# A change to a kernel

A Trainium2 kernel in raw Bass for eight cores. Each change is traced through the code before it is run; then its result is given, and at the end why.

## The inputs

From the reference program:

~~~python
D_MODEL = 1024
BATCH = 8
SEQ = 2048
DEPTH = 1
HEAD_DIM = 64
N_HEADS_A = 8
N_KV_A = 2
N_HEADS_B = 8
N_KV_B = 2
WIDTH_A = N_HEADS_A * HEAD_DIM
WIDTH_B = N_HEADS_B * HEAD_DIM
MIX_WIDTH = WIDTH_A + WIDTH_B
KV_A = N_KV_A * HEAD_DIM
KV_B = N_KV_B * HEAD_DIM
SPLIT_SIZES = (WIDTH_A, KV_A, KV_A, WIDTH_A, WIDTH_B, KV_B, KV_B, WIDTH_B)
IN_COLS = sum(SPLIT_SIZES)
Q_BLOCK = 128
WINDOW = 128
GRID_W = 64
ROPE_THETA = 10000.0
N_BUCKETS = 32
MAX_DISTANCE = 128
EPS = 1e-6
MASK_VALUE = -1e30
def setup_inputs(seed: int = 0) -> dict:
    key = jax.random.key(seed)
    ks = jax.random.split(key, 14)
    f32 = jnp.float32
    x = jax.random.normal(ks[0], (BATCH, SEQ, D_MODEL), f32)
    c = jax.random.normal(ks[1], (BATCH, D_MODEL), f32)
    w_ada = jax.random.normal(ks[2], (DEPTH, D_MODEL, 3 * D_MODEL), f32) * (0.3 * D_MODEL ** -0.5)
    b_ada = jax.random.normal(ks[3], (DEPTH, 3 * D_MODEL), f32) * 0.01
    g_pre = 1.0 + 0.05 * jax.random.normal(ks[4], (DEPTH, D_MODEL), f32)
    g_post = 1.0 + 0.05 * jax.random.normal(ks[5], (DEPTH, D_MODEL), f32)
    w_in = jax.random.normal(ks[6], (DEPTH, D_MODEL, IN_COLS), f32) * D_MODEL ** -0.5
    qn_a = 1.0 + 0.05 * jax.random.normal(ks[7], (DEPTH, HEAD_DIM), f32)
    kn_a = 1.0 + 0.05 * jax.random.normal(ks[8], (DEPTH, HEAD_DIM), f32)
    sink_b = jax.random.normal(ks[9], (DEPTH, N_HEADS_B), f32)
    w_out = jax.random.normal(ks[10], (DEPTH, MIX_WIDTH, D_MODEL), f32) * MIX_WIDTH ** -0.5
    rel_table = jax.random.normal(ks[11], (N_BUCKETS, N_HEADS_B), f32) * 0.5
    return {"x": x, "c": c, "w_ada": w_ada, "b_ada": b_ada, "g_pre": g_pre,
            "g_post": g_post, "w_in": w_in, "qn_a": qn_a, "kn_a": kn_a,
            "sink_b": sink_b, "w_out": w_out, "rel_table": rel_table}
~~~

## The kernel

This version passes the check below. Parts that the changes do not touch are left out, as marked.

~~~python
import contextlib
import numpy as np
import concourse.bass as bass
import concourse.mybir as mybir
from concourse.bass_utils import run_bass_kernel_spmd
F32 = mybir.dt.float32
BF16 = mybir.dt.bfloat16
AF = mybir.ActivationFunctionType
ALU = mybir.AluOpType
AX = mybir.AxisListType
S = 2048
D = 1024
NT = 16
KC = 8
EPS = 1e-6
N_CORES = 8
def _t5_bucket(rel):
    nb = 16
    max_exact = 8
    ret = (rel > 0).astype(np.int32) * nb
    n = np.abs(rel)
    nf = np.maximum(n, max_exact).astype(np.float32)
    large = max_exact + (np.log(nf / np.float32(max_exact)) / np.float32(np.log(128 / max_exact)) * np.float32(nb - max_exact)).astype(np.int32)
    large = np.minimum(large, nb - 1)
    return ret + np.where(n < max_exact, n, large)
def _constants():
# ... lines 27 to 34 left out
    rope = np.tile(np.concatenate([cos_a, cos_b, sin_a, sin_b], axis=1), (4, 1)).astype(np.float32)
# ... lines 36 to 46 left out
def build_program():
    nc = bass.Bass("TRN2", target_bir_lowering=False)
    def din(name, shape):
        return nc.dram_tensor(name, list(shape), F32, kind="ExternalInput").ap()
# ... lines 51 to 69 left out
    out_d = nc.dram_tensor("out", [S, D], F32, kind="ExternalOutput").ap()
    row_t = nc.dram_tensor("row", [8, 512], F32, kind="Internal")
    scr_t = nc.dram_tensor("scr", [8, 128, 512], F32, kind="Internal")
    scr_d = scr_t.ap()
    wada_v = wada_d.rearrange("c p (k n) -> c p k n", k=8)
    wcol_v = wcol_d.rearrange("c p (k n) -> c p k n", k=8)
    wout_v = wout_d.rearrange("(kc p) n -> p kc n", p=128)
    x_v = x_d.rearrange("(b p) d -> b p d", p=128)
    out_v = out_d.rearrange("(b p) d -> b p d", p=128)
    with contextlib.ExitStack() as stack:
        TOTAL_WORDS = 52880
        big = stack.enter_context(nc.sbuf_tensor("big", [128, TOTAL_WORDS], F32))
        psum = stack.enter_context(nc.psum_tensor("psum", [128, 8, 512], F32))
        def sem(name):
            return stack.enter_context(nc.semaphore(name))
        off = [0]
        def region(words):
            o = off[0]
            off[0] += words
            return o
# ... lines 90 to 103 left out
        def f32v(o, n, parts=slice(0, 128)):
            return big[parts, o:o + n]
        def bf16v(o, nwords, parts=slice(0, 128)):
            return big[parts, o:o + nwords].bitcast(BF16)
        hT = bf16v(o_hT, 8192).rearrange("p (k t) -> p k t", k=8)
        GT = bf16v(o_G, 8192).rearrange("p (k t) -> p k t", k=8)
        QKA = bf16v(o_QKA, 5120).rearrange("p (k t) -> p k t", k=5)
        QB = bf16v(o_QB, 4096).rearrange("p (k t) -> p k t", k=4)
        KB = bf16v(o_KB, 1024)
        V = bf16v(o_V, 2048).rearrange("p (b d) -> p b d", b=16)
        BT = f32v(o_BT, 3072).rearrange("p (h j) -> p h j", h=8)
        GG = f32v(o_GG, 1024)
        Wqkv = bf16v(o_W, 3584).rearrange("p (k n) -> p k n", k=8)
        wslot = [bf16v(o_W + i * 512, 512).rearrange("p (k n) -> p k n", k=8) for i in range(12)]
        woslot = [bf16v(o_W + i * 512, 512) for i in range(12)]
        wgate = bf16v(o_W + 7 * 512, 2048).rearrange("p (k n) -> p k n", k=8)
        grow = big[0:1, o_W + 2560:o_W + 3584]
        SLOT_KB, SLOT_QB, SLOT_GB = 7, (8, 9, 10, 11), (0, 1, 2, 3)
        SLOT_GA = (4, 5, 6, 4)
        SLOT_WO = (0, 1, 2, 3, 5, 6, 7, 8)
        sm = [o_SM]
        def small(words):
            o = sm[0]
            sm[0] += words
            return o
        cbf = bf16v(small(192), 192)
        ident_bf, sel_q, sel_k = cbf[:, 0:128], cbf[:, 128:256], cbf[:, 256:384]
        ones_bf = bf16v(small(32), 32)
# ... lines 132 to 144 left out
        ropec = f32v(small(192), 192)
        sinkb = f32v(small(8), 8)
        nsink = f32v(small(8), 8)
        nm = f32v(small(128), 128)
        den = f32v(small(128), 128)
        es = f32v(small(128), 128)
# ... lines 151 to 154 left out
        NXT = len(xt)
# ... lines 156 to 169 left out
        PT = [bf16v(o_A + i * 512, 512).rearrange("p (u q) -> p u q", u=2) for i in range(4)]
        Os = f32v(o_A + 2048, 512)
        Rs = f32v(o_A + 2560, 512)
        etmp = [f32v(o_A + 3072 + i * 512, 512) for i in range(2)]
        xg = [f32v(o_X + i * 512, 512) for i in range(2)]
        s4 = [f32v(o_B + i * 1536, 1536).rearrange("p (h j) -> p h j", h=4) for i in range(2)]
        P4 = [bf16v(o_B + 3072 + i * 768, 768).rearrange("p (h j) -> p h j", h=4) for i in range(2)]
        PTB = [bf16v(o_B + 4608 + i * 1536, 1536).rearrange("p (b q) -> p b q", b=24) for i in range(2)]
        ytile = [f32v(o_QKA + i * 1024, 1024) for i in range(3)]
        xr = [f32v(o_QB + i * 1024, 1024) for i in range(3)]
        junk5 = PT[0]
        def bank(b, parts=slice(0, 128)):
            return psum[parts, b, :]
        def bank_bf(b):
            return psum[:, b, :].bitcast(BF16)
        def t_bank(nt, f):
            return (0, 1, 4, 5)[f] if nt == 0 else f % 2
        lo, hi = slice(0, 64), slice(64, 128)
# ... lines 188 to 195 left out
        d_slot = [sem(f"d_slot{i}") for i in range(12)]
        d_wo = [sem(f"d_wo{i}") for i in range(8)]
        d_shuf = [sem(f"d_shuf{i}") for i in range(12)]
        d_ptb = [sem(f"d_ptb{i}") for i in range(2)]
        d_xr = [sem(f"d_xr{i}") for i in range(3)]
        d_out = [sem(f"d_out{i}") for i in range(3)]
        s_init, s_cexp, s_cact, s_mod, s_a1 = sem("s_init"), sem("s_cexp"), sem("s_cact"), sem("s_mod"), sem("s_a1")
# ... lines 203 to 207 left out
        s_qk, s_exp, s_pv, s_apc, s_ap = sem("s_qk"), sem("s_exp"), sem("s_pv"), sem("s_apc"), sem("s_ap")
        s_f, s_fev, s_tanh, s_gt = sem("s_f"), sem("s_fev"), sem("s_tanh"), sem("s_gt")
        s_g1, s_gr, s_g2, s_gg = sem("s_g1"), sem("s_gr"), sem("s_g2"), sem("s_gg")
        s_bqk, s_ttr, s_bts, s_bex, s_bes = sem("s_bqk"), sem("s_ttr"), sem("s_bts"), sem("s_bex"), sem("s_bes")
        s_bden, s_br, s_bn, s_bpv, s_bo = sem("s_bden"), sem("s_br"), sem("s_bn"), sem("s_bpv"), sem("s_bo")
        s_bp0 = sem("s_bp0")
        s_y, s_ysq, s_yln, s_yrstd, s_yt, s_yadd = sem("s_y"), sem("s_ysq"), sem("s_yln"), sem("s_yrstd"), sem("s_yt"), sem("s_yadd")
        def rope_banks(r):
            return (2, 3) if r % 2 == 0 else (4, 5)
        def n_rt(r):
            return 11 * (r // 3) + (0, 3, 7)[r % 3]
        pre_jobs = [("kb", 0, 0), ("qb", 0, 0), ("qb", 1, 0), ("qb", 2, 0), ("qb", 3, 0), ("kb", 0, 1), ("kb", 0, 2), ("kb", 0, 3)]
        NP = len(pre_jobs)
        itersA = [(hp, qc, kb) for hp in range(4) for qc in range(4) for kb in range(NT)]
        nA = len(itersA)
        def a_banks(i):
            return (0, 1) if i % 2 == 0 else (2, 3)
        OB1, OB2 = 4, 5
        nM = nA // 2
# ... lines 227 to 229 left out
        work = [[] for _ in range(nM)]
        feats = []
        def place(m, job):
            feats.append(job)
            work[m].append(job + (0,))
            work[m + 1].append(job + (1,))
        for G in range(16):
# ... lines 237 to 257 left out
        gate_number = {job: k for k, job in enumerate(gates)}
        in_bank6 = [w[0:3] for ws in work for w in ws if w[3] == 0] + [("bpv", NT - 1, 0)]
        order6 = {job: k for k, job in enumerate(in_bank6)}
        def keys(n):
            return (1 if n == 0 else 0), (2 if n == NT - 1 else 3)
        def sp_program(e):
# ... lines 264 to 283 left out
            for nt in range(4):
# ... lines 285 to 289 left out
                if nt == 1:
                    e.dma_start(out=scr_d, in_=bass.AP(row_t, 0, [[512, 8], [0, 128], [1, 512]])).then_inc(d_scr, 16)
                if nt == 2:
                    e.wait_ge(d_scr, 16)
                    e.dma_start(out=BT, in_=bass.AP(scr_t, 127, [[511, 128], [65536, 8], [1, 384]])).then_inc(d_bt, 16)
            e.dma_start(out=GG[0:1, :], in_=gpost_d).then_inc(d_gpost, 16)
            for n in range(NT):
                for hb in range(2):
                    e.wait_ge(s_bn, 2 * n + hb + 1)
                    if n == 0:
                        e.wait_ge(s_bp0, hb + 1)
                    if n >= 2:
                        e.wait_ge(s_bpv, n - 1)
                    e.dma_start_transpose(out=PTB[n % 2][:, 12 * hb:12 * hb + 12, :], in_=P4[hb].rearrange("p h j -> p (h j)")).then_inc(d_ptb[hb], 16)
                if n == 10:
                    e.wait_ge(s_fev, number[("ga", 2, 3)] + 1)
                    e.dma_start(out=grow, in_=bgate_d).then_inc(d_bgate, 16)
            for tb in range(3):
# ... lines 308 to 312 left out
                    e.dma_start(out=xr[tb % 3], in_=x_v[tb + 3]).then_inc(d_xr[tb % 3], 16)
            for i in range(3):
                e.wait_ge(d_out[i], 16 * len(range(i, NT, 3)))
        def sp_shuffle(e, r, nt):
            tsl = slice(nt * 512, (nt + 1) * 512)
            st = stage[r % 2]
            e.wait_ge(s_rst, r + 1)
            for q in range(4):
                if r % 3 == 0:
                    d0 = 64 * (q % 2) + 32 * (q // 2)
                    e.dma_start(out=QKA[d0:d0 + 32, 4, tsl], in_=st[32 * q:32 * q + 32, 0, :]).then_inc(d_shuf[r], 16)
                else:
                    for s in range(2):
                        d0 = 64 * (q // 2) + 32 * s
                        e.dma_start(out=QKA[d0:d0 + 32, 2 * (r % 3 - 1) + q % 2, tsl], in_=st[32 * q:32 * q + 32, s, :]).then_inc(d_shuf[r], 16)
        def pool_program(e):
# ... lines 329 to 347 left out
                e.dma_start(out=wslot[SLOT_GB[i]], in_=wcol_v[9 + i]).then_inc(d_slot[SLOT_GB[i]], 16)
                if i < 3:
                    e.dma_start(out=wslot[SLOT_GA[i]], in_=wcol_v[5 + i]).then_inc(d_slot[SLOT_GA[i]], 16)
            for n in range(NT):
                for hb in range(2):
                    pool_b_norm(e, n, hb)
                    if n >= 13 and n < 15:
                        for ch in (4 * (n - 13) + 2 * hb, 4 * (n - 13) + 2 * hb + 1):
                            if ch == 4:
                                e.wait_ge(s_g2, 2)
                            e.dma_start(out=woslot[SLOT_WO[ch]], in_=wout_v[:, ch, :]).then_inc(d_wo[ch], 16)
                if n == 4:
                    e.wait_ge(s_f, number[("ga", 0, 3)] + 1)
                    e.dma_start(out=wslot[SLOT_GA[3]], in_=wcol_v[8]).then_inc(d_slot[SLOT_GA[3]], 16)
                if n == 11:
                    e.wait_ge(s_f, number[("qb", 3, 3)] + 1)
                    e.dma_start(out=wgate, in_=wada_v[4]).then_inc(d_wgate, 16)
                if n == 12:
                    e.wait_ge(s_f, number[("gb", 3, 3)] + 1)
                    e.wait_ge(s_g1, 1)
                    e.dma_start(out=wgate, in_=wada_v[5]).then_inc(d_wgate, 16)
        def pool_rope(e, r):
            a, b = t1[r % 2], t2[r % 2]
            e.wait_ge(s_rt, n_rt(r + 1))
            if r >= 1 and r % 3 < 2:
                e.wait_ge(s_radd, 2 * r)
            if r % 3 == 0:
                e.tensor_tensor(out=a[lo, 0, :], in0=a[lo, 0, :], in1=b[lo, 0, :], op=ALU.subtract).then_inc(s_radd, 1)
                e.wait_ge(s_radd, 2 * r + 1)
                e.tensor_tensor(out=a[hi, 0, :], in0=a[hi, 0, :], in1=b[hi, 0, :], op=ALU.add).then_inc(s_radd, 1)
            else:
                e.tensor_tensor(out=a[:, 0, :], in0=a[:, 0, :], in1=b[:, 0, :], op=ALU.subtract).then_inc(s_radd, 1)
                e.tensor_tensor(out=a[:, 1, :], in0=a[:, 1, :], in1=b[:, 1, :], op=ALU.add).then_inc(s_radd, 1)
        def pool_b_norm(e, n, hb):
            c0, c1 = keys(n)
            jsl = slice(128 * c0, 128 * c1)
            i0 = 8 * n + 4 * hb
            e.wait_ge(s_br, 2 * n + hb + 1)
            if n == 0:
                e.memset(P4[hb][:, :, 0:128], 0.0).then_inc(s_bp0, 1)
            if n >= 1:
                e.wait_ge(d_ptb[hb], 16 * n)
            e.tensor_tensor(out=P4[hb][:, :, jsl], in0=s4[hb][:, :, jsl], in1=den[:, i0:i0 + 4].unsqueeze(2).broadcast_to([128, 4, 128 * (c1 - c0)]),
                            op=ALU.mult).then_inc(s_bn, 1)
        def pe_program(e):
            e.wait_ge(d_rel, 16)
            e.wait_ge(d_oh, 16)
            e.matmul(bank(6, slice(0, 8)), rel33, oh, start=True, stop=True).then_inc(s_brow, 1)
            e.wait_ge(d_cbf, 16)
            pe_transpose(e, 0, (0, 1, 2, 3))
# ... lines 398 to 431 left out
            for m in range(nM):
                if m + 1 < nM:
                    pe_a_qk(e, 2 * m + 2)
                    pe_a_qk(e, 2 * m + 3)
                pe_b_qk(e, m // 8, m % 8)
                pe_a_pv(e, 2 * m)
                pe_a_pv(e, 2 * m + 1)
                for k, a, b, part in work[m]:
                    if k == "bpv":
                        pe_b_pv(e, a)
# ... lines 442 to 453 left out
        def pe_transpose(e, nt, fills):
            for f in fills:
                tps = bank_bf(t_bank(nt, f)).rearrange("p (k t) -> p k t", k=2)
                if nt >= 1:
                    e.wait_ge(s_hT, 2 * (4 * nt + f - 1))
                for i in range(4):
                    e.wait_ge(s_xn, 4 * nt + i + 1)
                    for k in range(2):
                        kc = 2 * f + k
                        mm = e.transpose(tps[:, k, i * 128:(i + 1) * 128], xn[i][:, kc * 128:(kc + 1) * 128], ident_bf)
                mm.then_inc(s_T, 1)
# ... lines 465 to 485 left out
        def pe_rope_sum(e, r):
            e.wait_ge(s_rsq, r + 1)
            if r >= 1:
                e.wait_ge(s_rln, r)
            if r % 3 == 0:
                e.matmul(bank(6), sel_k, sq[r % 2][:, 0, :], start=True, stop=True).then_inc(s_rss, 1)
            else:
                e.matmul(bank(6), sel_q, sq[r % 2][:, 0, :], start=True, stop=False)
                e.matmul(bank(6), sel_q, sq[r % 2][:, 1, :], start=False, stop=True).then_inc(s_rss, 1)
        def pe_v(e, i):
            if i == 0:
                e.wait_ge(d_wv, 16)
                e.wait_ge(s_a1, 1)
            if i >= 1:
                e.wait_ge(s_vev, i)
            for half in range(2):
                tb = 2 * i + half
                for kc in range(KC):
                    mm = e.matmul(bank(7)[:, half * 256:(half + 1) * 256], hT[:, kc, tb * 128:(tb + 1) * 128], Wqkv[:, kc, 640:896],
                                  start=(kc == 0), stop=(kc == KC - 1))
            mm.then_inc(s_v, 1)
        def pe_pre(e, i):
            k, j, nt = pre_jobs[i]
            slot = SLOT_KB if k == "kb" else SLOT_QB[j]
            if nt == 0:
                e.wait_ge(d_slot[slot], 16)
            if i < 2:
                e.wait_ge(s_hT, 32)
            if i >= 2:
                e.wait_ge(s_pfe, i - 1)
            for kc in range(KC):
                mm = e.matmul(bank(i % 2), wslot[slot][:, kc, :], hT[:, kc, nt * 512:(nt + 1) * 512], start=(kc == 0), stop=(kc == KC - 1))
            mm.then_inc(s_pf, 1)
        def pe_a_qk(e, i):
            hp, qc, kb = itersA[i]
            sL, sU = a_banks(i)
            if hp == 0 and qc == 0 and kb % 4 == 0:
                e.wait_ge(d_shuf[3 * (kb // 4)], 64)
            if hp % 2 == 0 and kb == 0:
                e.wait_ge(d_shuf[3 * qc + 1 + hp // 2], 128)
            if i == 0:
                e.wait_ge(s_pfe, NP)
            if i == 1:
                e.wait_ge(s_rt, n_rt(11))
                e.wait_ge(s_rsq, 11)
            if i >= 2:
                e.wait_ge(s_exp, i - 1)
            qsl, ksl = slice(qc * 512, (qc + 1) * 512), slice(kb * 128, (kb + 1) * 128)
            e.matmul(bank(sL), QKA[lo, 4, ksl], QKA[lo, hp, qsl], start=True, stop=True)
            e.matmul(bank(sU), QKA[hi, 4, ksl], QKA[hi, hp, qsl], start=True, stop=True).then_inc(s_qk, 1)
        def pe_a_pv(e, i):
            hp, qc, kb = itersA[i]
            g = i // NT
            pt = PT[i % 4]
            st, sp_ = (kb == 0), (kb == NT - 1)
            if i == 0:
                e.wait_ge(s_rt, n_rt(12))
                e.wait_ge(s_vev, 8)
            if kb == 0 and g >= 1:
                e.wait_ge(s_apc, 2 * g)
            e.wait_ge(s_exp, i + 1)
            e.matmul(bank(OB1, lo), V[:, kb, 0:64], pt[:, 0, :], start=st, stop=sp_)
            e.matmul(bank(OB1, hi), V[:, kb, 64:128], pt[:, 1, :], start=st, stop=sp_)
            e.matmul(bank(OB2, lo), ones_bf, pt[:, 0, :], start=st, stop=sp_)
            e.matmul(bank(OB2, hi), ones_bf, pt[:, 1, :], start=st, stop=sp_).then_inc(s_pv, 1)
        def pe_wait_bank6(e, job):
            k = order6[job]
            if k == 0:
                e.wait_ge(s_rln, 12)
                return
            kind, a, b = in_bank6[k - 1]
            if kind == "bpv":
                e.wait_ge(s_bo, a + 1)
            elif kind == "g1":
                e.wait_ge(s_gr, 2 * a + 1)
            elif kind == "g2":
                e.wait_ge(s_gg, a + 1)
            else:
                e.wait_ge(s_fev, number[(kind, a, b)] + 1)
# ... lines 565 to 581 left out
        def pe_gate(e, n):
            e.wait_ge(d_wgate, 16 * (n + 1))
            pe_wait_bank6(e, ("g1", n, 0))
            for kc in range(KC):
                mm = e.matmul(bank(6, slice(0, 1)), cact_bf[:, kc:kc + 1], wgate[:, kc, :], start=(kc == 0), stop=(kc == KC - 1))
            mm.then_inc(s_g1, 1)
        def pe_gate_bcast(e, n):
            pe_wait_bank6(e, ("g2", n, 0))
            e.wait_ge(s_gr, 2 * n + 2)
            e.matmul(bank(6), ones_f[0:1, :], grow[:, n * 512:(n + 1) * 512], start=True, stop=True).then_inc(s_g2, 1)
        def pe_b_qk(e, n, h):
            j, parts = 2 * (h // 4) + h % 2, (lo, hi)[(h // 2) % 2]
            c0, c1 = keys(n)
            ksl = slice(128 * (n - 1 + c0), 128 * (n - 1 + c1))
            qsl = slice(128 * n, 128 * (n + 1))
            if n == 0 and h == 0:
                e.wait_ge(s_pfe, NP)
                e.wait_ge(s_vev, 8)
            else:
                e.wait_ge(s_ttr, 8 * n + h)
            if h == 0 and n % 4 == 0 and n >= 4:
                e.wait_ge(s_fev, number[("qb", 3, n // 4)] + 1)
            e.matmul(bank(7)[:, 0:128 * (c1 - c0)], QB[parts, j, qsl], KB[parts, ksl], start=True, stop=True).then_inc(s_bqk, 1)
        def pe_b_pv(e, n):
            c0, c1 = keys(n)
            pt = PTB[n % 2].rearrange("p (g u j c) q -> p g u j c q", g=2, u=2, j=2)
            pe_wait_bank6(e, ("bpv", n, 0))
            for hb in range(2):
                e.wait_ge(d_ptb[hb], 16 * (n + 1))
            for c in range(c0, c1):
                for u, parts in ((0, lo), (1, hi)):
                    mm = e.matmul(bank(6, parts), V[:, n - 1 + c, 128 + 64 * u:192 + 64 * u], pt[:, :, u, :, c, :], start=(c == c0), stop=(c == c1 - 1))
            mm.then_inc(s_bpv, 1)
        def pe_out(e, tb):
            b0 = 0 if tb % 2 == 0 else 2
            if tb % 4 == 0:
                e.wait_ge(s_ap, 6 * (13 + tb // 4))
            e.wait_ge(s_bo, tb + 1)
            if tb < 2:
                e.wait_ge(s_exp, nA - 1 + tb)
            if tb >= 2:
                e.wait_ge(s_yt, tb - 1)
            for n in range(2):
                for ch in range(8):
                    mm = e.matmul(bank(b0 + n), GT[:, ch, tb * 128:(tb + 1) * 128], woslot[SLOT_WO[ch]][:, n * 512:(n + 1) * 512],
                                  start=(ch == 0), stop=(ch == 7))
            mm.then_inc(s_y, 1)
        def act_program(e):
# ... lines 630 to 657 left out
                act_rope_rq(e, r + 2)
            for i in range(len(pre_jobs)):
                act_pre(e, i)
            for m in range(nM + 1):
                if m < nM:
                    act_a_exp(e, 2 * m)
                    act_a_exp(e, 2 * m + 1)
                if m >= 1:
                    act_b_exp(e, (m - 1) // 8, (m - 1) % 8)
                    for k, a, b, part in work[m - 1]:
                        if k in ("ga", "gb") and part == 1:
                            act_tanh(e, k, a, b)
            for tb in range(NT):
                b0 = 0 if tb % 2 == 0 else 2
                yps = psum[:, b0:b0 + 2, :]
                e.wait_ge(s_y, tb + 1)
                e.activation(out=junk5, in_=yps, func=AF.Square, accum_out=ss5[:, tb:tb + 1]).then_inc(s_ysq, 1)
                e.wait_ge(s_ysq, tb + 1)
                e.activation(out=rstd5[:, tb:tb + 1], in_=ss5[:, tb:tb + 1], func=AF.Ln, scale=1.0 / D, bias=4 * EPS).then_inc(s_yln, 1)
                e.wait_ge(s_yln, tb + 1)
                e.activation(out=rstd5[:, tb:tb + 1], in_=rstd5[:, tb:tb + 1], func=AF.Exp, scale=-0.5).then_inc(s_yrstd, 1)
# ... lines 679 to 691 left out
        def act_rope_sq(e, r):
            ba, bb = rope_banks(r)
            e.wait_ge(s_rmm, r + 1)
            if r >= 2:
                e.wait_ge(s_rss, r - 1)
            if r % 3 == 0:
                e.activation(out=sq[r % 2][:, 0, :], in_=bank(ba), func=AF.Square).then_inc(s_rsq, 1)
            else:
                e.activation(out=sq[r % 2], in_=psum[:, ba:ba + 2, :], func=AF.Square).then_inc(s_rsq, 1)
        def act_rope_rq(e, r):
            e.wait_ge(s_rss, r + 1)
            if r >= 2:
                e.wait_ge(s_rst, r - 1)
            e.activation(out=rq[r % 2], in_=bank(6), func=AF.Ln, scale=1.0 / 64, bias=EPS).then_inc(s_rln, 1)
            e.wait_ge(s_rln, r + 1)
            e.activation(out=rq[r % 2], in_=rq[r % 2], func=AF.Exp, scale=-0.5).then_inc(s_rrq, 1)
        def act_v(e, i):
            e.wait_ge(s_v, i + 1)
            e.activation(out=V[:, 2 * i:2 * i + 2, :], in_=bank(7).rearrange("p (b d) -> p b d", b=2), func=AF.Copy).then_inc(s_vev, 1)
        def act_pre(e, i):
            k, j, nt = pre_jobs[i]
            tsl = slice(nt * 512, (nt + 1) * 512)
            e.wait_ge(s_pf, i + 1)
            if i == 0:
                e.wait_ge(s_xn, NT)
            e.activation(out=KB[:, tsl] if k == "kb" else QB[:, j, tsl], in_=bank(i % 2), func=AF.Copy).then_inc(s_pfe, 1)
        def act_a_exp(e, i):
            sL, sU = a_banks(i)
            e.wait_ge(s_qk, i + 1)
            if i == 0:
                e.wait_ge(s_rt, n_rt(12))
            if i >= 4:
                e.wait_ge(s_pv, i - 3)
            e.activation(out=PT[i % 4], in_=psum[:, sL:sL + 2, :], func=AF.Exp, scale=0.125).then_inc(s_exp, 1)
        def act_tanh(e, k, j, nt):
            g = gate_number[(k, j, nt)]
            e.wait_ge(s_fev, number[(k, j, nt)] + 1)
            if g >= 2:
                e.wait_ge(s_gt, g - 1)
            e.activation(out=etmp[g % 2], in_=xg[g % 2], func=AF.Tanh, scale=0.5).then_inc(s_tanh, 1)
        def act_b_exp(e, n, h):
            c0, c1 = keys(n)
            jsl = slice(128 * c0, 128 * c1)
            t = s4[h // 4][:, h % 4, jsl]
            e.wait_ge(s_ttr, 8 * n + h + 1)
            e.activation(out=t, in_=t, func=AF.Exp, scale=-1.0, bias=nm[:, 8 * n + h:8 * n + h + 1], accum_out=den[:, 8 * n + h:8 * n + h + 1]).then_inc(s_bex, 1)
            if h % 4 == 3:
                i0 = 8 * n + h - 3
                e.wait_ge(s_bts, 2 * n + h // 4 + 1)
                e.activation(out=es[:, i0:i0 + 4], in_=es[:, i0:i0 + 4], func=AF.Exp).then_inc(s_bes, 1)
        def dve_program(e):
            e.memset(ones_bf, 1.0).then_inc(s_init, 1)
            e.memset(ones_f, 1.0).then_inc(s_init, 1)
            e.memset(ss1, 0.0).then_inc(s_init, 1)
            e.memset(ss5, 0.0).then_inc(s_init, 1)
            e.memset(den, 0.0).then_inc(s_init, 1)
            e.memset(nm, 0.0).then_inc(s_init, 1)
            e.wait_ge(s_cexp, 1)
            e.tensor_scalar(out=e_sb, in0=e_sb, scalar1=1.0, scalar2=1.0, op0=ALU.add, op1=ALU.mult).then_inc(s_cact, 1)
# ... lines 751 to 800 left out
            for m in range(nM + 5):
                G, k8 = m // 8, m % 8
                if m < nM:
                    dve_b_scores(e, G, k8)
                if m < nM and k8 == 7:
                    dve_a_copy(e, G)
                for k, a, b, part in (work[m] if m < nM else ()):
                    if k == "bpv":
# ... lines 809 to 812 left out
                        dve_gate_copy(e, a)
                    elif part == 1:
                        dve_feat(e, k, a, b)
                if G >= 1 and k8 < 4:
                    dve_a_recip(e, G - 1, k8)
                if G >= 1 and k8 == 4:
                    dve_a_post(e, G - 1)
                for k, a, b, part in (work[m - 2] if 2 <= m < nM + 2 else ()):
                    if k in ("ga", "gb") and part == 1:
                        dve_gt(e, k, a, b)
                if m >= 2 and m - 2 < nM and (m - 2) % 4 == 3:
                    dve_b_den(e, (m - 2) // 8, ((m - 2) % 8) // 4)
            for tb in range(NT):
                b0 = 0 if tb % 2 == 0 else 2
                yi = tb % 3
# ... lines 828 to 830 left out
                e.scalar_tensor_tensor(out=ytile[yi].rearrange("p (u q) -> p u q", u=2), in0=psum[:, b0:b0 + 2, :], scalar=rstd5[:, tb:tb + 1],
                                       in1=GG.rearrange("p (u q) -> p u q", u=2), op0=ALU.mult, op1=ALU.mult).then_inc(s_yt, 1)
                e.wait_ge(s_yt, tb + 1)
                e.wait_ge(d_xr[yi], 16 * (tb // 3 + 1))
# ... lines 835 to 837 left out
        def dve_xn(e, nt):
            e.wait_ge(s_rstd, nt + 1)
            if nt >= 1:
                e.wait_ge(s_T, 4 * nt)
            for i in range(4):
                tb = 4 * nt + i
                e.tensor_scalar_mul(out=xn[i], in0=xt[tb % NXT], scalar1=rstd1[:, tb:tb + 1]).then_inc(s_xn, 1)
        def dve_hT(e, nt, fills):
            for f in fills:
                src = bank_bf(t_bank(nt, f)).rearrange("p (k t) -> p k t", k=2)
                e.wait_ge(s_T, 4 * nt + f + 1)
                for k in range(2):
                    kc = 2 * f + k
                    e.tensor_scalar(out=hT[:, kc, nt * 512:(nt + 1) * 512], in0=src[:, k, :], scalar1=a1[:, kc:kc + 1], scalar2=modT[:, kc:kc + 1],
                                    op0=ALU.mult, op1=ALU.add).then_inc(s_hT, 1)
# ... lines 853 to 872 left out
        def dve_rope_out(e, r):
            e.wait_ge(s_radd, 2 * r + 2)
            e.wait_ge(s_rrq, r + 1)
            if r >= 2:
                e.wait_ge(d_shuf[r - 2], 64 if (r - 2) % 3 == 0 else 128)
            if r % 3 == 0:
                e.tensor_tensor(out=stage[r % 2][:, 0, :], in0=t1[r % 2][:, 0, :], in1=rq[r % 2], op=ALU.mult).then_inc(s_rst, 1)
            else:
                e.tensor_tensor(out=stage[r % 2], in0=t1[r % 2], in1=rq[r % 2].unsqueeze(1).broadcast_to([128, 2, 512]), op=ALU.mult).then_inc(s_rst, 1)
        def dve_a_copy(e, g):
            e.wait_ge(s_pv, NT * (g + 1))
            if g >= 1:
                e.wait_ge(s_ap, 6 * g)
            e.tensor_copy(out=Rs, in_=bank(OB2)).then_inc(s_apc, 1)
            e.tensor_copy(out=Os, in_=bank(OB1)).then_inc(s_apc, 1)
        def dve_a_recip(e, g, k):
            qsl = slice(128 * k, 128 * k + 128)
            if k == 0:
                e.wait_ge(s_apc, 2 * g + 2)
            e.reciprocal(out=Rs[:, qsl], in_=Rs[:, qsl]).then_inc(s_ap, 1)
        def dve_a_post(e, g):
            hp, qc = g // 4, g % 4
            qsl = slice(qc * 512, (qc + 1) * 512)
            e.wait_ge(s_ap, 6 * g + 4)
            e.wait_ge(s_gt, gate_number[("ga", hp, qc)] + 1)
            e.tensor_tensor(out=Rs, in0=Rs, in1=GT[:, hp, qsl], op=ALU.mult).then_inc(s_ap, 1)
            e.wait_ge(s_ap, 6 * g + 5)
            e.tensor_tensor(out=GT[:, hp, qsl], in0=Os, in1=Rs, op=ALU.mult).then_inc(s_ap, 1)
        def dve_feat(e, k, j, nt):
            tsl = slice(nt * 512, (nt + 1) * 512)
            e.wait_ge(s_f, number[(k, j, nt)] + 1)
            if k == "qb":
                e.tensor_copy(out=QB[:, j, tsl], in_=bank(6)).then_inc(s_fev, 1)
            else:
                g = gate_number[(k, j, nt)]
                if g >= 2:
                    e.wait_ge(s_gt, g - 1)
                e.tensor_copy(out=xg[g % 2], in_=bank(6)).then_inc(s_fev, 1)
        def dve_gt(e, k, j, nt):
            g = gate_number[(k, j, nt)]
            e.wait_ge(s_tanh, g + 1)
            e.scalar_tensor_tensor(out=GT[:, j if k == "ga" else 4 + j, nt * 512:(nt + 1) * 512], in0=etmp[g % 2], scalar=1.0, in1=xg[g % 2],
                                   op0=ALU.add, op1=ALU.mult).then_inc(s_gt, 1)
        def dve_gate_row(e, n):
            nsl = slice(n * 512, (n + 1) * 512)
            e.wait_ge(d_bgate, 16)
            e.wait_ge(d_gpost, 16)
            e.wait_ge(s_g1, n + 1)
            e.tensor_tensor(out=grow[:, nsl], in0=bank(6, slice(0, 1)), in1=grow[:, nsl], op=ALU.add).then_inc(s_gr, 1)
            e.wait_ge(s_gr, 2 * n + 1)
            e.tensor_tensor(out=grow[:, nsl], in0=grow[:, nsl], in1=GG[0:1, nsl], op=ALU.mult).then_inc(s_gr, 1)
        def dve_gate_copy(e, n):
            e.wait_ge(s_g2, n + 1)
            e.tensor_copy(out=GG[:, n * 512:(n + 1) * 512], in_=bank(6)).then_inc(s_gg, 1)
        def dve_b_scores(e, n, h):
            hb = h // 4
            c0, c1 = keys(n)
            jsl = slice(128 * c0, 128 * c1)
            e.wait_ge(s_bqk, 8 * n + h + 1)
            if n >= 1 and h % 4 == 0:
                e.wait_ge(s_bn, 2 * (n - 1) + hb + 1)
            e.tensor_tensor_reduce(out=s4[hb][:, h % 4, jsl], in0=bank(7)[:, 0:128 * (c1 - c0)], in1=BT[:, h, jsl], scale=-0.125,
                                   scalar=nsink[:, h:h + 1], op0=ALU.add, op1=ALU.min, accum_out=nm[:, 8 * n + h:8 * n + h + 1]).then_inc(s_ttr, 1)
            if h % 4 == 3:
                i0 = 8 * n + h - 3
                e.wait_ge(s_ttr, 8 * n + h + 1)
                e.tensor_tensor(out=es[:, i0:i0 + 4], in0=nm[:, i0:i0 + 4], in1=sinkb[:, h - 3:h + 1], op=ALU.add).then_inc(s_bts, 1)
        def dve_b_den(e, n, hb):
            i0 = 8 * n + 4 * hb
            k = 2 * n + hb
            e.wait_ge(s_bex, 4 * k + 4)
            e.wait_ge(s_bes, k + 1)
            e.tensor_tensor(out=den[:, i0:i0 + 4], in0=den[:, i0:i0 + 4], in1=es[:, i0:i0 + 4], op=ALU.add).then_inc(s_bden, 1)
            e.wait_ge(s_bden, k + 1)
            e.reciprocal(out=den[:, i0:i0 + 4], in_=den[:, i0:i0 + 4]).then_inc(s_br, 1)
        def dve_b_out(e, n):
            nsl = slice(128 * n, 128 * (n + 1))
            e.wait_ge(s_bpv, n + 1)
            if n % 4 == 0:
                e.wait_ge(s_gt, gate_number[("gb", 3, n // 4)] + 1)
            e.tensor_tensor(out=GT[:, 4:8, nsl], in0=bank(6).rearrange("p (j q) -> p j q", j=4), in1=GT[:, 4:8, nsl],
                            op=ALU.mult).then_inc(s_bo, 1)
        with nc.Block() as block:
            @block.sync
            def _(e):
                sp_program(e)
            @block.gpsimd
            def _(e):
                pool_program(e)
            @block.tensor
            def _(e):
                pe_program(e)
            @block.scalar
            def _(e):
                act_program(e)
            @block.vector
            def _(e):
                dve_program(e)
    mybir.codegen_inst_isa_subclasses(nc)
    return nc
def _host_inputs(x, c, w_ada, b_ada, g_pre, g_post, w_in, qn_a, kn_a, sink_b, w_out, rel_table):
# ... lines 974 to 988 left out
    qa, ka, va, ga = w_in[:, 0:512], w_in[:, 512:640], w_in[:, 640:768], w_in[:, 768:1280]
    qb, kb, vb, gb = w_in[:, 1280:1792], w_in[:, 1792:1920], w_in[:, 1920:2048], w_in[:, 2048:2560]
# ... lines 991 to 997 left out
    def by_partition(w):
        return np.ascontiguousarray(w.reshape(8, 128, -1).transpose(1, 0, 2).reshape(128, -1))
# ... lines 1000 to 1007 left out
    gains[:, 0] = np.tile(qn[first], 4)
    gains[:, 1] = np.tile(qn[second], 4)
# ... lines 1010 to 1035 left out
_NC_CACHE = {}
def kernel(x, c, w_ada, b_ada, g_pre, g_post, w_in, qn_a, kn_a, sink_b, w_out, rel_table):
    in_maps = _host_inputs(x, c, w_ada, b_ada, g_pre, g_post, w_in, qn_a, kn_a, sink_b, w_out, rel_table)
    if "nc" not in _NC_CACHE:
        _NC_CACHE["nc"] = build_program()
    nc = _NC_CACHE["nc"]
    res = run_bass_kernel_spmd(nc, in_maps, core_ids=list(range(N_CORES)))
    out = np.stack([np.asarray(r["out"], np.float32) for r in res.results], axis=0)
    return out
~~~

## The check

Each version is built for the chip and then run in the instruction-level simulator with its race detector on. The run must end, and the outputs must be finite and agree with the reference within bounds. A version can fail by a data race, a semaphore race, a deadlock, NaN or inf, wrong values, a read of memory that it has not written, or a refusal by the build. The simulator fills memory that was never written with NaN and refuses most reads of bytes that still belong to an earlier tile.

## Change 1, to the kernel above

~~~diff
--- before.py
+++ after.py
@@ -71,6 +71,8 @@
     row_t = nc.dram_tensor("row", [8, 512], F32, kind="Internal")
     scr_t = nc.dram_tensor("scr", [8, 128, 512], F32, kind="Internal")
     scr_d = scr_t.ap()
+    sum_t = nc.dram_tensor("sums", [4, 512], F32, kind="Internal")
+    rec_t = nc.dram_tensor("recs", [2, 512], F32, kind="Internal")
     wada_v = wada_d.rearrange("c p (k n) -> c p k n", k=8)
     wcol_v = wcol_d.rearrange("c p (k n) -> c p k n", k=8)
     wout_v = wout_d.rearrange("(kc p) n -> p kc n", p=128)
@@ -170,6 +172,8 @@
         PT = [bf16v(o_A + i * 512, 512).rearrange("p (u q) -> p u q", u=2) for i in range(4)]
         Os = f32v(o_A + 2048, 512)
         Rs = f32v(o_A + 2560, 512)
+        sums = ropec[0:32, 0:64]
+        recs = ropec[0:32, 64:96]
         etmp = [f32v(o_A + 3072 + i * 512, 512) for i in range(2)]
         xg = [f32v(o_X + i * 512, 512) for i in range(2)]
         s4 = [f32v(o_B + i * 1536, 1536).rearrange("p (h j) -> p h j", h=4) for i in range(2)]
@@ -196,6 +200,7 @@
         d_slot = [sem(f"d_slot{i}") for i in range(12)]
         d_wo = [sem(f"d_wo{i}") for i in range(8)]
         d_shuf = [sem(f"d_shuf{i}") for i in range(12)]
+        d_s1, d_s2, d_r1, d_r2 = sem("d_s1"), sem("d_s2"), sem("d_r1"), sem("d_r2")
         d_ptb = [sem(f"d_ptb{i}") for i in range(2)]
         d_xr = [sem(f"d_xr{i}") for i in range(3)]
         d_out = [sem(f"d_out{i}") for i in range(3)]
@@ -210,7 +215,7 @@
         s_g1, s_gr, s_g2, s_gg = sem("s_g1"), sem("s_gr"), sem("s_g2"), sem("s_gg")
         s_bqk, s_ttr, s_bts, s_bex, s_bes = sem("s_bqk"), sem("s_ttr"), sem("s_bts"), sem("s_bex"), sem("s_bes")
         s_bden, s_br, s_bn, s_bpv, s_bo = sem("s_bden"), sem("s_br"), sem("s_bn"), sem("s_bpv"), sem("s_bo")
-        s_bp0 = sem("s_bp0")
+        s_bp0, s_bsh, s_pp = sem("s_bp0"), sem("s_bsh"), sem("s_pp")
         s_y, s_ysq, s_yln, s_yrstd, s_yt, s_yadd = sem("s_y"), sem("s_ysq"), sem("s_yln"), sem("s_yrstd"), sem("s_yt"), sem("s_yadd")
         def rope_banks(r):
             return (2, 3) if r % 2 == 0 else (4, 5)
@@ -295,7 +300,9 @@
             e.dma_start(out=GG[0:1, :], in_=gpost_d).then_inc(d_gpost, 16)
             for n in range(NT):
                 for hb in range(2):
-                    e.wait_ge(s_bn, 2 * n + hb + 1)
+                    if hb == 1:
+                        sp_sums(e, n)
+                    e.wait_ge(s_bn, 4 * (2 * n + hb) + 4)
                     if n == 0:
                         e.wait_ge(s_bp0, hb + 1)
                     if n >= 2:
@@ -313,6 +320,15 @@
                     e.dma_start(out=xr[tb % 3], in_=x_v[tb + 3]).then_inc(d_xr[tb % 3], 16)
             for i in range(3):
                 e.wait_ge(d_out[i], 16 * len(range(i, NT, 3)))
+        def sp_sums(e, g):
+            e.wait_ge(s_apc, 2 * g + 1)
+            e.dma_start(out=sum_t.ap(), in_=Rs[0:97:32, :]).then_inc(d_s1, 16)
+            e.wait_ge(d_s1, 16 * (g + 1))
+            e.dma_start(out=sums.rearrange("p (r j) -> p r j", r=4), in_=sum_t.ap().rearrange("r (p j) -> p r j", j=16)).then_inc(d_s2, 16)
+            e.wait_ge(s_ap, 2 * g + 2)
+            e.dma_start(out=rec_t.ap().rearrange("u (p j) -> p u j", j=16), in_=recs.rearrange("p (u j) -> p u j", u=2)).then_inc(d_r1, 16)
+            e.wait_ge(d_r1, 16 * (g + 1))
+            e.dma_start(out=Rs, in_=bass.AP(rec_t, 0, [[512, 2], [0, 64], [1, 512]])).then_inc(d_r2, 16)
         def sp_shuffle(e, r, nt):
             tsl = slice(nt * 512, (nt + 1) * 512)
             st = stage[r % 2]
@@ -348,14 +364,22 @@
                 e.dma_start(out=wslot[SLOT_GB[i]], in_=wcol_v[9 + i]).then_inc(d_slot[SLOT_GB[i]], 16)
                 if i < 3:
                     e.dma_start(out=wslot[SLOT_GA[i]], in_=wcol_v[5 + i]).then_inc(d_slot[SLOT_GA[i]], 16)
-            for n in range(NT):
-                for hb in range(2):
-                    pool_b_norm(e, n, hb)
-                    if n >= 13 and n < 15:
-                        for ch in (4 * (n - 13) + 2 * hb, 4 * (n - 13) + 2 * hb + 1):
-                            if ch == 4:
-                                e.wait_ge(s_g2, 2)
-                            e.dma_start(out=woslot[SLOT_WO[ch]], in_=wout_v[:, ch, :]).then_inc(d_wo[ch], 16)
+            for m in range(nM + 3):
+                if m < nM:
+                    pool_b_shift(e, m // 8, m % 8)
+                if m >= 8 and m % 8 == 5:
+                    pool_a_post(e, m // 8 - 1)
+                if m < 6 or m % 4 != 2:
+                    continue
+                n, hb = (m - 6) // 8, (m - 6) // 4 % 2
+                pool_b_norm(e, n, hb)
+                if n >= 13 and n < 15:
+                    for ch in (4 * (n - 13) + 2 * hb, 4 * (n - 13) + 2 * hb + 1):
+                        if ch == 4:
+                            e.wait_ge(s_g2, 2)
+                        e.dma_start(out=woslot[SLOT_WO[ch]], in_=wout_v[:, ch, :]).then_inc(d_wo[ch], 16)
+                if hb == 0:
+                    continue
                 if n == 4:
                     e.wait_ge(s_f, number[("ga", 0, 3)] + 1)
                     e.dma_start(out=wslot[SLOT_GA[3]], in_=wcol_v[8]).then_inc(d_slot[SLOT_GA[3]], 16)
@@ -366,6 +390,7 @@
                     e.wait_ge(s_f, number[("gb", 3, 3)] + 1)
                     e.wait_ge(s_g1, 1)
                     e.dma_start(out=wgate, in_=wada_v[5]).then_inc(d_wgate, 16)
+            pool_a_post(e, 15)
         def pool_rope(e, r):
             a, b = t1[r % 2], t2[r % 2]
             e.wait_ge(s_rt, n_rt(r + 1))
@@ -387,8 +412,23 @@
                 e.memset(P4[hb][:, :, 0:128], 0.0).then_inc(s_bp0, 1)
             if n >= 1:
                 e.wait_ge(d_ptb[hb], 16 * n)
-            e.tensor_tensor(out=P4[hb][:, :, jsl], in0=s4[hb][:, :, jsl], in1=den[:, i0:i0 + 4].unsqueeze(2).broadcast_to([128, 4, 128 * (c1 - c0)]),
-                            op=ALU.mult).then_inc(s_bn, 1)
+            for h in range(4):
+                e.tensor_scalar(out=P4[hb][:, h, jsl], in0=s4[hb][:, h, jsl], scalar1=den[:, i0 + h:i0 + h + 1], scalar2=1.0,
+                                op0=ALU.mult, op1=ALU.mult).then_inc(s_bn, 1)
+        def pool_b_shift(e, n, h):
+            c0, c1 = keys(n)
+            t = s4[h // 4][:, h % 4, 128 * c0:128 * c1]
+            e.wait_ge(s_ttr, 8 * n + h + 1)
+            e.tensor_scalar(out=t, in0=t, scalar1=-1.0, scalar2=nm[:, 8 * n + h:8 * n + h + 1], op0=ALU.mult, op1=ALU.add).then_inc(s_bsh, 1)
+        def pool_a_post(e, g):
+            hp, qc = g // 4, g % 4
+            qsl = slice(qc * 512, (qc + 1) * 512)
+            e.wait_ge(d_r2, 16 * (g + 1))
+            e.wait_ge(s_apc, 2 * g + 2)
+            e.wait_ge(s_gt, gate_number[("ga", hp, qc)] + 1)
+            e.tensor_tensor(out=Rs, in0=Rs, in1=GT[:, hp, qsl], op=ALU.mult).then_inc(s_pp, 1)
+            e.wait_ge(s_pp, 2 * g + 1)
+            e.tensor_tensor(out=GT[:, hp, qsl], in0=Os, in1=Rs, op=ALU.mult).then_inc(s_pp, 1)
         def pe_program(e):
             e.wait_ge(d_rel, 16)
             e.wait_ge(d_oh, 16)
@@ -434,8 +474,7 @@
                     pe_a_qk(e, 2 * m + 2)
                     pe_a_qk(e, 2 * m + 3)
                 pe_b_qk(e, m // 8, m % 8)
-                pe_a_pv(e, 2 * m)
-                pe_a_pv(e, 2 * m + 1)
+                pe_a_pv(e, m)
                 for k, a, b, part in work[m]:
                     if k == "bpv":
                         pe_b_pv(e, a)
@@ -533,21 +572,22 @@
             qsl, ksl = slice(qc * 512, (qc + 1) * 512), slice(kb * 128, (kb + 1) * 128)
             e.matmul(bank(sL), QKA[lo, 4, ksl], QKA[lo, hp, qsl], start=True, stop=True)
             e.matmul(bank(sU), QKA[hi, 4, ksl], QKA[hi, hp, qsl], start=True, stop=True).then_inc(s_qk, 1)
-        def pe_a_pv(e, i):
-            hp, qc, kb = itersA[i]
-            g = i // NT
-            pt = PT[i % 4]
-            st, sp_ = (kb == 0), (kb == NT - 1)
-            if i == 0:
+        def pe_a_pv(e, m):
+            g = 2 * m // NT
+            if m == 0:
                 e.wait_ge(s_rt, n_rt(12))
                 e.wait_ge(s_vev, 8)
-            if kb == 0 and g >= 1:
+            if m % 8 == 0 and g >= 1:
                 e.wait_ge(s_apc, 2 * g)
-            e.wait_ge(s_exp, i + 1)
-            e.matmul(bank(OB1, lo), V[:, kb, 0:64], pt[:, 0, :], start=st, stop=sp_)
-            e.matmul(bank(OB1, hi), V[:, kb, 64:128], pt[:, 1, :], start=st, stop=sp_)
-            e.matmul(bank(OB2, lo), ones_bf, pt[:, 0, :], start=st, stop=sp_)
-            e.matmul(bank(OB2, hi), ones_bf, pt[:, 1, :], start=st, stop=sp_).then_inc(s_pv, 1)
+            for i in (2 * m, 2 * m + 1):
+                kb = i % NT
+                e.wait_ge(s_exp, i + 1)
+                for u, parts in ((0, lo), (1, hi)):
+                    e.matmul(bank(OB1, parts), V[:, kb, 64 * u:64 * u + 64], PT[i % 4][:, u, :], start=(kb == 0), stop=(kb == NT - 1))
+            for k in range(4):
+                mm = e.matmul(bank(OB2, slice(32 * k, 32 * k + 32)), ones_bf[:, 0:32], PT[(2 * m + k % 2) % 4][:, k // 2, :],
+                              start=(m % 8 == 0), stop=(m % 8 == 7))
+            mm.then_inc(s_pv, 1)
         def pe_wait_bank6(e, job):
             k = order6[job]
             if k == 0:
@@ -615,7 +655,7 @@
         def pe_out(e, tb):
             b0 = 0 if tb % 2 == 0 else 2
             if tb % 4 == 0:
-                e.wait_ge(s_ap, 6 * (13 + tb // 4))
+                e.wait_ge(s_pp, 2 * (13 + tb // 4))
             e.wait_ge(s_bo, tb + 1)
             if tb < 2:
                 e.wait_ge(s_exp, nA - 1 + tb)
@@ -658,15 +698,15 @@
                 act_rope_rq(e, r + 2)
             for i in range(len(pre_jobs)):
                 act_pre(e, i)
-            for m in range(nM + 1):
+            for m in range(nM + 3):
                 if m < nM:
                     act_a_exp(e, 2 * m)
                     act_a_exp(e, 2 * m + 1)
-                if m >= 1:
-                    act_b_exp(e, (m - 1) // 8, (m - 1) % 8)
-                    for k, a, b, part in work[m - 1]:
-                        if k in ("ga", "gb") and part == 1:
-                            act_tanh(e, k, a, b)
+                if m >= 6 and m % 4 == 2:
+                    act_b_exp(e, (m - 6) // 8, (m - 6) // 4 % 2)
+                for k, a, b, part in (work[m - 2] if m >= 2 and m - 2 < nM else ()):
+                    if k in ("ga", "gb") and part == 1:
+                        act_tanh(e, k, a, b)
             for tb in range(NT):
                 b0 = 0 if tb % 2 == 0 else 2
                 yps = psum[:, b0:b0 + 2, :]
@@ -721,7 +761,7 @@
             if i == 0:
                 e.wait_ge(s_rt, n_rt(12))
             if i >= 4:
-                e.wait_ge(s_pv, i - 3)
+                e.wait_ge(s_pv, (i - 4) // 2 + 1)
             e.activation(out=PT[i % 4], in_=psum[:, sL:sL + 2, :], func=AF.Exp, scale=0.125).then_inc(s_exp, 1)
         def act_tanh(e, k, j, nt):
             g = gate_number[(k, j, nt)]
@@ -729,16 +769,15 @@
             if g >= 2:
                 e.wait_ge(s_gt, g - 1)
             e.activation(out=etmp[g % 2], in_=xg[g % 2], func=AF.Tanh, scale=0.5).then_inc(s_tanh, 1)
-        def act_b_exp(e, n, h):
+        def act_b_exp(e, n, hb):
             c0, c1 = keys(n)
-            jsl = slice(128 * c0, 128 * c1)
-            t = s4[h // 4][:, h % 4, jsl]
-            e.wait_ge(s_ttr, 8 * n + h + 1)
-            e.activation(out=t, in_=t, func=AF.Exp, scale=-1.0, bias=nm[:, 8 * n + h:8 * n + h + 1], accum_out=den[:, 8 * n + h:8 * n + h + 1]).then_inc(s_bex, 1)
-            if h % 4 == 3:
-                i0 = 8 * n + h - 3
-                e.wait_ge(s_bts, 2 * n + h // 4 + 1)
-                e.activation(out=es[:, i0:i0 + 4], in_=es[:, i0:i0 + 4], func=AF.Exp).then_inc(s_bes, 1)
+            k = 2 * n + hb
+            t = s4[hb][:, :, 128 * c0:128 * c1]
+            i0 = 8 * n + 4 * hb
+            e.wait_ge(s_bts, k + 1)
+            e.activation(out=es[:, i0:i0 + 4], in_=es[:, i0:i0 + 4], func=AF.Exp).then_inc(s_bes, 1)
+            e.wait_ge(s_bsh, 4 * k + 4)
+            e.activation(out=t, in_=t, func=AF.Exp).then_inc(s_bex, 1)
         def dve_program(e):
             e.memset(ones_bf, 1.0).then_inc(s_init, 1)
             e.memset(ones_f, 1.0).then_inc(s_init, 1)
@@ -802,6 +841,10 @@
                 G, k8 = m // 8, m % 8
                 if m < nM:
                     dve_b_scores(e, G, k8)
+                if m >= 6 and m < nM + 3 and m % 4 == 2:
+                    dve_b_den(e, (m - 6) // 8, (m - 6) // 4 % 2)
+                if G >= 1 and k8 == 2:
+                    dve_a_recip(e, G - 1)
                 if m < nM and k8 == 7:
                     dve_a_copy(e, G)
                 for k, a, b, part in (work[m] if m < nM else ()):
@@ -813,15 +856,9 @@
                         dve_gate_copy(e, a)
                     elif part == 1:
                         dve_feat(e, k, a, b)
-                if G >= 1 and k8 < 4:
-                    dve_a_recip(e, G - 1, k8)
-                if G >= 1 and k8 == 4:
-                    dve_a_post(e, G - 1)
-                for k, a, b, part in (work[m - 2] if 2 <= m < nM + 2 else ()):
+                for k, a, b, part in (work[m - 3] if 3 <= m < nM + 3 else ()):
                     if k in ("ga", "gb") and part == 1:
                         dve_gt(e, k, a, b)
-                if m >= 2 and m - 2 < nM and (m - 2) % 4 == 3:
-                    dve_b_den(e, (m - 2) // 8, ((m - 2) % 8) // 4)
             for tb in range(NT):
                 b0 = 0 if tb % 2 == 0 else 2
                 yi = tb % 3
@@ -880,24 +917,20 @@
             else:
                 e.tensor_tensor(out=stage[r % 2], in0=t1[r % 2], in1=rq[r % 2].unsqueeze(1).broadcast_to([128, 2, 512]), op=ALU.mult).then_inc(s_rst, 1)
         def dve_a_copy(e, g):
-            e.wait_ge(s_pv, NT * (g + 1))
+            e.wait_ge(s_pv, 8 * (g + 1))
             if g >= 1:
-                e.wait_ge(s_ap, 6 * g)
+                e.wait_ge(s_pp, 2 * g)
             e.tensor_copy(out=Rs, in_=bank(OB2)).then_inc(s_apc, 1)
             e.tensor_copy(out=Os, in_=bank(OB1)).then_inc(s_apc, 1)
-        def dve_a_recip(e, g, k):
-            qsl = slice(128 * k, 128 * k + 128)
-            if k == 0:
-                e.wait_ge(s_apc, 2 * g + 2)
-            e.reciprocal(out=Rs[:, qsl], in_=Rs[:, qsl]).then_inc(s_ap, 1)
-        def dve_a_post(e, g):
-            hp, qc = g // 4, g % 4
-            qsl = slice(qc * 512, (qc + 1) * 512)
-            e.wait_ge(s_ap, 6 * g + 4)
-            e.wait_ge(s_gt, gate_number[("ga", hp, qc)] + 1)
-            e.tensor_tensor(out=Rs, in0=Rs, in1=GT[:, hp, qsl], op=ALU.mult).then_inc(s_ap, 1)
-            e.wait_ge(s_ap, 6 * g + 5)
-            e.tensor_tensor(out=GT[:, hp, qsl], in0=Os, in1=Rs, op=ALU.mult).then_inc(s_ap, 1)
+        def dve_a_recip(e, g):
+            part = sums.rearrange("p (u s j) -> p u s j", u=2, s=2)
+            rec = recs.rearrange("p (u j) -> p u j", u=2)
+            e.wait_ge(d_s2, 16 * (g + 1))
+            if g >= 1:
+                e.wait_ge(d_r1, 16 * g)
+            e.tensor_tensor(out=rec, in0=part[:, :, 0, :], in1=part[:, :, 1, :], op=ALU.add).then_inc(s_ap, 1)
+            e.wait_ge(s_ap, 2 * g + 1)
+            e.reciprocal(out=recs, in_=recs).then_inc(s_ap, 1)
         def dve_feat(e, k, j, nt):
             tsl = slice(nt * 512, (nt + 1) * 512)
             e.wait_ge(s_f, number[(k, j, nt)] + 1)
@@ -930,7 +963,7 @@
             jsl = slice(128 * c0, 128 * c1)
             e.wait_ge(s_bqk, 8 * n + h + 1)
             if n >= 1 and h % 4 == 0:
-                e.wait_ge(s_bn, 2 * (n - 1) + hb + 1)
+                e.wait_ge(s_bn, 4 * (2 * (n - 1) + hb) + 4)
             e.tensor_tensor_reduce(out=s4[hb][:, h % 4, jsl], in0=bank(7)[:, 0:128 * (c1 - c0)], in1=BT[:, h, jsl], scale=-0.125,
                                    scalar=nsink[:, h:h + 1], op0=ALU.add, op1=ALU.min, accum_out=nm[:, 8 * n + h:8 * n + h + 1]).then_inc(s_ttr, 1)
             if h % 4 == 3:
@@ -938,12 +971,15 @@
                 e.wait_ge(s_ttr, 8 * n + h + 1)
                 e.tensor_tensor(out=es[:, i0:i0 + 4], in0=nm[:, i0:i0 + 4], in1=sinkb[:, h - 3:h + 1], op=ALU.add).then_inc(s_bts, 1)
         def dve_b_den(e, n, hb):
+            c0, c1 = keys(n)
             i0 = 8 * n + 4 * hb
             k = 2 * n + hb
-            e.wait_ge(s_bex, 4 * k + 4)
+            e.wait_ge(s_bex, k + 1)
+            e.tensor_reduce(out=den[:, i0:i0 + 4], in_=s4[hb][:, :, 128 * c0:128 * c1], axis=AX.X, op=ALU.add).then_inc(s_bden, 1)
+            e.wait_ge(s_bden, 2 * k + 1)
             e.wait_ge(s_bes, k + 1)
             e.tensor_tensor(out=den[:, i0:i0 + 4], in0=den[:, i0:i0 + 4], in1=es[:, i0:i0 + 4], op=ALU.add).then_inc(s_bden, 1)
-            e.wait_ge(s_bden, k + 1)
+            e.wait_ge(s_bden, 2 * k + 2)
             e.reciprocal(out=den[:, i0:i0 + 4], in_=den[:, i0:i0 + 4]).then_inc(s_br, 1)
         def dve_b_out(e, n):
             nsl = slice(128 * n, 128 * (n + 1))
~~~

### Trace

1. Hunks in order.
 - DRAM `sums` [4,512], `recs` [2,512]; SBUF `sums`, `recs` inside `ropec`.
 - New semaphores d_s1, d_s2, d_r1, d_r2, s_bsh, s_pp.
 - SP: s_bn target 4(2n+hb)+4, and `sp_sums(n)` before the hb=1 transpose.
 - Pool: loop over m with shift, a_post and norm; norm is four tensor_scalar ops.
 - PE: `pe_a_pv(m)` handles two key blocks; the row sums go to four quadrants of bank 5; pe_out waits on s_pp.
 - ACT: one B exp per half at m%4==2, tanh two steps late, a new s_pv target.
 - DVE: den before work, recip on [32,32], dve_gt three steps late, s_pv 8(g+1), s_pp 2g, den by tensor_reduce.

2. Row sums. k=0..3 writes partitions 32k..32k+31 from PT[(2m+k%2)%4], half k//2. At m=0 that is (PT0,u0), (PT1,u0), (PT0,u1), (PT1,u1); at m=1 it is PT2 and PT3. Start is at m%8==0 and stop at m%8==7, so each quadrant collects eight blocks of one parity. Do four groups open in bank 5 clear one another? The Trainium skill's PSUM page limits the clear to the quadrants written, so no. Column tile 96 with M=32 is a valid position. All 128 rows are written before `Rs` copies them.

3. Layout. `Rs[0:97:32,:]` gives rows 0,32,64,96, so r=2u+s. `sums` is [32,4,16]; recip splits it (u s j) and adds s=0 to s=1, which is the full sum for u. `recs` goes to rec_t row u at position 16p+j. The return AP `[[512,2],[0,64],[1,512]]` gives row 0 to partitions 0–63 and row 1 to 64–127, matching OB1 halves. Its 2×64×512 elements equal 128×512; source and destination differ in rank. Whether the builder objects to rank is not shown by the printed lines.

4. PT reuse. s_pv now rises once per m. exp i=4 overwrites PT0 and waits for 1, the end of m=0; i=5 waits for 1; i=255 waits for 126, m=125, which used blocks 250 and 251. Correct. The last ones matmul carries the increment, and matmuls complete in program order.

5. Round trip, trip g. SP waits `s_apc` 2g+1 (Rs copied), then d_s1, then loads sums. recip waits d_s2 16(g+1) and reaches s_ap 2g+2; SP then stores recs, waits d_r1 and overwrites Rs. The earlier Rs read ended at d_s1. Is rec_t rewritten by trip g+1 while d_r2 of trip g still reads? SP's store needs s_ap 2g+4, hence d_s2 and s_apc 2g+3; that copy waited `s_pp` 2g+2, and a_post(g) had waited d_r2 16(g+1). The chain orders it. sum_t: the next store follows SP's wait on s_ap 2g+2, behind d_s2. Each DMA semaphore has one transfer in flight.

6. Bytes of `ropec`. The rope tables are dead once sums is first written: s_apc≥1 follows PE's `s_rt, n_rt(12)` wait. The rope readers themselves are in left-out code, but that count covers them as far as the printed names show. recs is written by the add before the reciprocal, with a wait on s_ap 2g+1 between; the next add waits d_r1 16(g+1).

7. Softmax B. The old exp was exp(−s+nm); the shift makes −s+nm after s_ttr, and ACT takes exp after s_bsh 4k+4. den was an accumulator and is now tensor_reduce over X, giving [128,4] over the same keys; n=0 uses columns 128..383. The add waits s_bden 2k+1 and the reciprocal 2k+2. Norm reads after s_br. scores overwriting s4 waits s_bn 4(2(n−1)+hb)+4, all four heads. P4 keeps its d_ptb wait; the transpose waits for all four writes. Pool shift to Pool norm passes through ACT and DVE. Operands are SBUF, so Pool may use them.

8. Pool a_post. It waits d_r2, s_apc 2g+2 and s_gt, and has s_pp between its two ops. The next a_copy waits s_pp 2g, covering Rs and Os. pe_out tb=0 waits s_pp 26, groups 0..12, i.e. hp 3 qc 0; tb=12 waits 32. Trips: m=13 gives g=0, m=125 gives 14, the tail gives 15.

9. Deadlock around m. Half (n,0) is normalised at m=8n+6, (n,1) at 8n+10. DVE scores at 8n+12 needs (n,1) from Pool's 8n+10: earlier. ACT b_exp at m needs shift m−3. DVE den at m needs ACT's a_exp up to 2m+1, whose QK is issued in PE trip m−1. SP's transpose (n,1) now also needs recip(n), in DVE trip 8n+10 after den and before `work`. Can PE's bpv(n) sit earlier than that? In the old order den(n,1) came at 8n+9 after that trip's work, so bpv had to be at 8n+10 or later, and PE issues b_qk(8n+10) before that work. No cycle.

10. Gate timing. Old a_post(g) ran at 8g+12 before gt in that trip, so ga's second part is at w≤8g+9. New gt is at ≤8g+12, while Pool wants it at 8g+13. DVE reaching 8g+12 needs nothing beyond Pool's 8g+10. Closed. xg reuse: feat g needs gt g−2 at w+3 in an earlier trip; jobs spanning two trips each and sharing bank 6 give a distance of four if they do not overlap. Does `dve_b_out(n)`, n%4==0, come after the gt of ("gb",3,n/4), now one trip later? Its wait precedes dve_gt in the same trip, so bpv must be at w+4 or later where w+3 sufficed. The placement is in left-out lines, so this is unsettled; a tight placement would hang.

11. Ends. ACT runs to m=130, DVE to 132, Pool to 130; half (15,1) is at 130 for all three, recip(15) at m=130, tanh of work[127] at 129 and gt at 130. All inside range. Pool's weight loads at n=4, 11, 12 follow norm(n,1) at m=42, 98, 106. ga(0,3) was needed by a_post(3) at Pool trip 37, so the wait at 42 is met; qb(3,3) is needed at PE trip 96, before 98. The gb(3,3) wait again rests on left-out placement.

12. Weighing. No printed line leaves a race, wrong index or illegal operand. The riskiest access is the DMA write back into `Rs`; d_s1 orders it behind the read, and `e.wait_ge(d_r2, 16 * (g + 1))` protects the consumer. The residual danger is a hang from the later gate product, with builder rank handling second. The forecast is a pass.

Verdict before the run: it passes the check (chance of passing: 73 in 100).

### Result

The version passed the check. It also gave the right result on a Trainium2 chip.

## Why change 1 passed

A near version deadlocked:

~~~text
DeadlockException: Deadlock detected!
simulate(): machine quiescent with 5 timeline(s) still parked — deadlock:
  Core 0: PE is stuck at I-4799 (EventSemaphore, just after kernel.py:653): d_wo0 (Sem143) is 0 and must be >= 16. Nothing found on this core adds to it.
  Core 0: SP is stuck at I-408 (EventSemaphore, just before kernel.py:318): s_yadd (Sem233) is 0 and must be >= 1. DVE I-7552 (TensorTensor, kernel.py:872) would add 1, but comes 4 instructions after I-7548, where DVE is stuck; 15 more instructions would add to it.
[cut]
~~~

From that version to this one:

~~~diff
--- before.py
+++ after.py
@@ -374,11 +374,11 @@
                 n, hb = (m - 6) // 8, (m - 6) // 4 % 2
                 pool_b_norm(e, n, hb)
+                if n >= 13 and n < 15:
+                    for ch in (4 * (n - 13) + 2 * hb, 4 * (n - 13) + 2 * hb + 1):
+                        if ch == 4:
+                            e.wait_ge(s_g2, 2)
+                        e.dma_start(out=woslot[SLOT_WO[ch]], in_=wout_v[:, ch, :]).then_inc(d_wo[ch], 16)
                 if hb == 0:
                     continue
-                    if n >= 13 and n < 15:
-                        for ch in (4 * (n - 13) + 2 * hb, 4 * (n - 13) + 2 * hb + 1):
-                            if ch == 4:
-                                e.wait_ge(s_g2, 2)
-                            e.dma_start(out=woslot[SLOT_WO[ch]], in_=wout_v[:, ch, :]).then_inc(d_wo[ch], 16)
                 if n == 4:
                     e.wait_ge(s_f, number[("ga", 0, 3)] + 1)
~~~

The place where the near version broke is Pool's rewritten loop. The old `for n` / `for hb` nest became trips of m, with `if hb == 0: continue` guarding the n == 4, 11 and 12 loads. The eight w_out loads are due for both halves of n = 13 and 14, at m = 110, 114, 118 and 122, giving ch 0–1, 2–3, 4–5 and 6–7. The passing version puts `if n >= 13 and n < 15:` directly after `pool_b_norm(e, n, hb)`, ahead of that `continue`.

The near version had the same block indented under `if hb == 0:` after `continue`, so it was unreachable and no load was emitted. The message shows this: PE is stuck with d_wo0 at 0 needing 16, and "Nothing found on this core adds to it". SP's stall on s_yadd is downstream: the message says that the DVE instruction that would add to it comes 4 after the one where DVE is stuck. The rule comes from the code: a wait needs an increment that is actually emitted.

The moved loads keep their guards. The n == 12 wait on gb(3,3) precedes slots 0–3, and `e.wait_ge(s_g2, 2)` precedes ch 4, whose slot 5 overlaps `grow`.

The reciprocal round trip holds by s_apc, d_s1, d_s2, s_ap, d_r1, d_r2 and s_pp, whose counts rise by 16 per trip for the DMAs and by 2 per group for s_apc, s_ap and s_pp.

The trace in hindsight. The forecast was right, resting on step 5 (the DMA round trip) and steps 9 to 11 (no cycle). The gap is that step 11 checked Pool's loads at n = 4, 11 and 12 but not the w_out loads at n = 13 and 14, the very lines the near version broke; nor did step 1 list their move. Steps 10 and 11 left the placement of gb(3, ·) against bpv and the n = 12 load open, because the job placement is in left-out lines; step 6 likewise left the `ropec` readers. The result settles these for this program: no hang and no race reported. It also settles the builder's acceptance of the different ranks in the copy into `Rs`, doubted in step 3.

To carry over. When a nested loop is flattened into trips with an early `continue`, list every DMA the old body issued and check that each is still reached, for each half, before the wait that counts its semaphore.
